# Forget-gate log-sigmoid recomputed with tokens on partitions, using PE transposes in and out of the TURNED bank

A Trainium2 kernel in raw Bass, reviewed for correctness before it was run.

## The reference

~~~python
import jax, jax.numpy as jnp
from jax import lax
import numpy as np
D_MODEL = 2048
BATCH = 1
SEQ = 256
DEPTH = 1
DEC_BATCH = 1
DEC_SEQ = 64
PAST_LEN = 128
CHUNK = 64
N_PAST_CHUNKS = 8
A_REACH = N_PAST_CHUNKS * CHUNK
HEAD_DIM = 128
H_A = 8
H_B = 8
W_A = H_A * HEAD_DIM
W_B = H_B * HEAD_DIM
REL_CLIP = 128
N_REL = 2 * REL_CLIP + 1
D_FF = 4 * D_MODEL
D_PLE = 256
Q_BLOCK = 128
RMS_EPS = 1e-6
D_IN = 3 * W_A + 3 * W_B + H_B + 2 * D_MODEL
SPLITS = [int(s) for s in np.cumsum([W_A, W_A, W_A, W_B, W_B, W_B, H_B, D_MODEL])]
SCALE = HEAD_DIM ** -0.5
NEG = -1e30
kernel_name = 'hybrid_chunkband_fox_stream_step'
def rmsnorm(x, g):
    x32 = x.astype(jnp.float32)
    y = x32 * lax.rsqrt(jnp.mean(x32 * x32, axis=-1, keepdims=True) + RMS_EPS)
    return (y * g.astype(jnp.float32)).astype(x.dtype)
def heads(t, h):
    return t.reshape(t.shape[:-1] + (h, HEAD_DIM))
def mix_inputs(h, g_mix, w_in, b_f):
    n = rmsnorm(h, g_mix)
    u = n @ w_in
    qa, ka, va, qb, kb, vb, fl, ga, gb = jnp.split(u, SPLITS, axis=-1)
    logf = jax.nn.log_sigmoid(fl.astype(jnp.float32) + b_f.astype(jnp.float32))
    return (heads(qa, H_A), heads(ka, H_A), heads(va, H_A),
            heads(qb, H_B), heads(kb, H_B), heads(vb, H_B), logf, ga, gb)
def rel_bias_lookup(table, dist):
    idx = np.clip(dist, -REL_CLIP, REL_CLIP) + REL_CLIP
    return jnp.take(table.astype(jnp.float32), jnp.asarray(idx), axis=1)
def band_attn_prompt(q, k, v, table):
    b, s, h, d = q.shape
    nc = s // CHUNK
    n_off = N_PAST_CHUNKS + 1
    qc = q.reshape(b, nc, CHUNK, h, d)
    pad = jnp.zeros((b, A_REACH, h, d), k.dtype)
    kp = jnp.concatenate([pad, k], axis=1).reshape(b, nc + N_PAST_CHUNKS, CHUNK, h, d)
    vp = jnp.concatenate([pad.astype(v.dtype), v], axis=1).reshape(b, nc + N_PAST_CHUNKS, CHUNK, h, d)
    scores = jnp.concatenate(
        [jnp.einsum('bcihd,bcjhd->bhcij', qc, kp[:, j:j + nc]) for j in range(n_off)],
        axis=-1).astype(jnp.float32) * SCALE
    kk = np.arange(n_off * CHUNK)
    k_chunk = kk // CHUNK - N_PAST_CHUNKS
    k_pos = k_chunk * CHUNK + kk % CHUNK
    q_pos = np.arange(CHUNK)
    bias = rel_bias_lookup(table, q_pos[:, None] - k_pos[None, :])
    valid = (np.arange(nc)[:, None] + k_chunk[None, :]) >= 0
    scores = jnp.where(valid[None, None, :, None, :], scores + bias[:, None], NEG)
    probs = jax.nn.softmax(scores, axis=-1).astype(v.dtype)
    out = sum(jnp.einsum('bhcij,bcjhd->bcihd', probs[..., j * CHUNK:(j + 1) * CHUNK], vp[:, j:j + nc])
              for j in range(n_off))
    return out.reshape(b, s, h, d)
def band_attn_sample(q, k_new, v_new, k_cache, v_cache, table):
    t = q.shape[1]
    L = k_cache.shape[1]
    k = jnp.concatenate([k_cache.astype(k_new.dtype), k_new], axis=1)
    v = jnp.concatenate([v_cache.astype(v_new.dtype), v_new], axis=1)
    scores = jnp.einsum('bqhd,bkhd->bhqk', q, k).astype(jnp.float32) * SCALE
    k_pos = np.concatenate([np.arange(L) - L, np.arange(t)])
    bias = rel_bias_lookup(table, np.arange(t)[:, None] - k_pos[None, :])
    probs = jax.nn.softmax(scores + bias[None], axis=-1).astype(v.dtype)
    out = jnp.einsum('bhqk,bkhd->bqhd', probs, v)
    return out, k[:, -L:], v[:, -L:]
def fox_prompt(q, k, v, logf):
    b, s, h, d = q.shape
    nb = s // Q_BLOCK
    Fk = jnp.cumsum(logf, axis=1).transpose(0, 2, 1)
    qb = q.reshape(b, nb, Q_BLOCK, h, d).transpose(1, 0, 2, 3, 4)
    Fq = Fk.reshape(b, h, nb, Q_BLOCK).transpose(2, 0, 1, 3)
    qpos = jnp.arange(s).reshape(nb, Q_BLOCK)
    kpos = jnp.arange(s)
    def block(args):
        qi, fqi, pi = args
        sc = (jnp.einsum('bqhd,bkhd->bhqk', qi, k).astype(jnp.float32) * SCALE
              + (fqi[..., None] - Fk[:, :, None, :]))
        sc = jnp.where(pi[:, None] >= kpos[None, :], sc, NEG)
        p = jax.nn.softmax(sc, axis=-1).astype(v.dtype)
        return jnp.einsum('bhqk,bkhd->bqhd', p, v)
    out = lax.map(block, (qb, Fq, qpos))
    return out.transpose(1, 0, 2, 3, 4).reshape(b, s, h, d)
def fox_sample(q, k_new, v_new, lf_new, k_cache, v_cache, lf_cache):
    t = q.shape[1]
    L = k_cache.shape[1]
    k = jnp.concatenate([k_cache.astype(k_new.dtype), k_new], axis=1)
    v = jnp.concatenate([v_cache.astype(v_new.dtype), v_new], axis=1)
    lf = jnp.concatenate([lf_cache.astype(jnp.float32), lf_new], axis=1)
    F = jnp.cumsum(lf, axis=1).transpose(0, 2, 1)
    sc = (jnp.einsum('bqhd,bkhd->bhqk', q, k).astype(jnp.float32) * SCALE
          + (F[:, :, L:, None] - F[:, :, None, :]))
    mask = (L + np.arange(t))[:, None] >= np.arange(L + t)[None, :]
    sc = jnp.where(mask[None, None], sc, NEG)
    p = jax.nn.softmax(sc, axis=-1).astype(v.dtype)
    return jnp.einsum('bhqk,bkhd->bqhd', p, v)
def finish_layer(h, oa, ob, ga, gb, ple, w_a_proj, w_b_proj, w_o, g_mlp, w_up, w_down,
                 g_ple, w_ple_gate, w_ple_proj):
    ya = oa.reshape(oa.shape[:2] + (W_A,)) @ w_a_proj
    yb = ob.reshape(ob.shape[:2] + (W_B,)) @ w_b_proj
    m = jax.nn.sigmoid(ga) * ya + jax.nn.sigmoid(gb) * yb
    h = h + m @ w_o
    a = rmsnorm(h, g_mlp) @ w_up
    h = h + jnp.square(jax.nn.relu(a)) @ w_down
    gate = jax.nn.sigmoid(rmsnorm(h, g_ple) @ w_ple_gate)
    return h + (ple.astype(h.dtype) @ w_ple_proj) * gate
def setup_inputs(seed: int = 0) -> dict:
    key = jax.random.key(seed)
    ks = jax.random.split(key, 32)
    f32 = jnp.float32
    la = min(A_REACH, PAST_LEN)
    def nrm(k, shape, scale=1.0):
        return jax.random.normal(k, shape, f32) * scale
    def gain(k, shape):
        return 1.0 + 0.05 * jax.random.normal(k, shape, f32)
    return {
        'x_prompt': nrm(ks[0], (BATCH, SEQ, D_MODEL)),
        'x_sample': nrm(ks[1], (DEC_BATCH, DEC_SEQ, D_MODEL)),
        'p_prompt': nrm(ks[2], (DEPTH, BATCH, SEQ, D_PLE)),
        'p_sample': nrm(ks[3], (DEPTH, DEC_BATCH, DEC_SEQ, D_PLE)),
        'cache_a_k': nrm(ks[4], (DEPTH, DEC_BATCH, la, H_A, HEAD_DIM)),
        'cache_a_v': nrm(ks[5], (DEPTH, DEC_BATCH, la, H_A, HEAD_DIM)),
        'cache_b_k': nrm(ks[6], (DEPTH, DEC_BATCH, PAST_LEN, H_B, HEAD_DIM)),
        'cache_b_v': nrm(ks[7], (DEPTH, DEC_BATCH, PAST_LEN, H_B, HEAD_DIM)),
        'cache_b_logf': jax.nn.log_sigmoid(3.0 + nrm(ks[8], (DEPTH, DEC_BATCH, PAST_LEN, H_B))),
        'g_mix': gain(ks[9], (DEPTH, D_MODEL)),
        'w_in': nrm(ks[10], (DEPTH, D_MODEL, D_IN), D_MODEL ** -0.5),
        'b_f': 3.0 + 0.5 * jax.random.normal(ks[11], (DEPTH, H_B), f32),
        'rel_bias': nrm(ks[12], (DEPTH, H_A, N_REL), 0.1),
        'w_a_proj': nrm(ks[13], (DEPTH, W_A, D_MODEL), W_A ** -0.5),
        'w_b_proj': nrm(ks[14], (DEPTH, W_B, D_MODEL), W_B ** -0.5),
        'w_o': nrm(ks[15], (DEPTH, D_MODEL, D_MODEL), D_MODEL ** -0.5),
        'g_mlp': gain(ks[16], (DEPTH, D_MODEL)),
        'w_up': nrm(ks[17], (DEPTH, D_MODEL, D_FF), D_MODEL ** -0.5),
        'w_down': nrm(ks[18], (DEPTH, D_FF, D_MODEL), D_FF ** -0.5),
        'g_ple': gain(ks[19], (DEPTH, D_MODEL)),
        'w_ple_gate': nrm(ks[20], (DEPTH, D_MODEL, D_MODEL), D_MODEL ** -0.5),
        'w_ple_proj': nrm(ks[21], (DEPTH, D_PLE, D_MODEL), D_PLE ** -0.5),
        'g_final': gain(ks[22], (D_MODEL,)),
    }
def reference(x_prompt, x_sample, p_prompt, p_sample, cache_a_k, cache_a_v, cache_b_k,
              cache_b_v, cache_b_logf, g_mix, w_in, b_f, rel_bias, w_a_proj, w_b_proj, w_o,
              g_mlp, w_up, w_down, g_ple, w_ple_gate, w_ple_proj, g_final):
    sa_kp, sa_vp, sb_kp, sb_vp, sb_lp = [], [], [], [], []
    sa_ks, sa_vs, sb_ks, sb_vs, sb_ls = [], [], [], [], []
    hp, hs = x_prompt, x_sample
    for i in range(DEPTH):
        qa, ka, va, qb, kb, vb, lf, ga, gb = mix_inputs(hp, g_mix[i], w_in[i], b_f[i])
        oa = band_attn_prompt(qa, ka, va, rel_bias[i])
        ob = fox_prompt(qb, kb, vb, lf)
        la = min(A_REACH, hp.shape[1])
        sa_kp.append(ka[:, -la:])
        sa_vp.append(va[:, -la:])
        sb_kp.append(kb)
        sb_vp.append(vb)
        sb_lp.append(lf)
        hp = finish_layer(hp, oa, ob, ga, gb, p_prompt[i], w_a_proj[i], w_b_proj[i], w_o[i],
                          g_mlp[i], w_up[i], w_down[i], g_ple[i], w_ple_gate[i], w_ple_proj[i])
        qa, ka, va, qb, kb, vb, lf, ga, gb = mix_inputs(hs, g_mix[i], w_in[i], b_f[i])
        oa, nka, nva = band_attn_sample(qa, ka, va, cache_a_k[i], cache_a_v[i], rel_bias[i])
        ob = fox_sample(qb, kb, vb, lf, cache_b_k[i], cache_b_v[i], cache_b_logf[i])
        sa_ks.append(nka)
        sa_vs.append(nva)
        sb_ks.append(kb)
        sb_vs.append(vb)
        sb_ls.append(lf)
        hs = finish_layer(hs, oa, ob, ga, gb, p_sample[i], w_a_proj[i], w_b_proj[i], w_o[i],
                          g_mlp[i], w_up[i], w_down[i], g_ple[i], w_ple_gate[i], w_ple_proj[i])
    y_prompt = rmsnorm(hp, g_final)
    y_sample = rmsnorm(hs, g_final)
    return (y_prompt, y_sample,
            jnp.stack(sa_kp), jnp.stack(sa_vp), jnp.stack(sb_kp), jnp.stack(sb_vp), jnp.stack(sb_lp),
            jnp.stack(sa_ks), jnp.stack(sa_vs), jnp.stack(sb_ks), jnp.stack(sb_vs), jnp.stack(sb_ls))
_drawn_inputs = setup_inputs
def setup_inputs(seed=0):
    import zlib
    import numpy as np
    out = dict(_drawn_inputs(seed))
    spreads = {}
    factors = {'cache_b_logf': 20.643, 'rel_bias': 7.67, 'g_ple': 22.38}
    for name, (base, spread) in spreads.items():
        noise = np.random.default_rng([zlib.crc32(name.encode()), seed]).standard_normal(out[name].shape)
        drawn = base * np.exp(spread * noise) if base else spread * noise
        out[name] = __import__('jax').numpy.asarray(drawn.astype(out[name].dtype))
    for name, factor in factors.items():
        out[name] = (out[name] * factor).astype(out[name].dtype)
    return out
~~~

## The kernel before

This version passed the check below.

Parts that the change does not touch are left out, as marked.

~~~python
import numpy as np
import concourse.bass as bass
from concourse import mybir
F32 = mybir.dt.float32
F32R = mybir.dt.float32r
ALU = mybir.AluOpType
ACT = mybir.ActivationFunctionType
AX_X = mybir.AxisListType.X
P = 128
D_MODEL = 2048
HEADS = 8
HD = 128
PAST = 128
NEW = 64
SEQ = 256
TOK = NEW + SEQ
KEYS = PAST + TOK
KB = D_MODEL // P
D_FF = 4 * D_MODEL
QUARTERS = D_FF // D_MODEL
D_PLE = 256
CHUNK = 64
SLAB_KB = 8
SLAB = SLAB_KB * P
SLOTS = 4
EPS = 1e-6
SCALE = HD ** -0.5
NEG = -1e30
REL_CLIP = 128
BIAS_ROW = 384
S0, S1 = 0, PAST + NEW
P0, P1, P2 = S1, S1 + P, S1 + P + SEQ
UNITS = 2 * HEADS
T_UNIT = 0
T_MERGE = T_UNIT + 3 * UNITS
T_OUT = T_MERGE + 3 * KB
T_FF = T_OUT + KB
T_PLE = T_FF + QUARTERS * 2 * KB
T_GATE = T_PLE + 2
T_END = T_GATE + KB
MIX, MLP, PLE, FINAL = range(4)
HEAD = 3
HEAD_SLABS = [2 * t for t in range(HEAD)] + [2 * t + 1 for t in range(HEAD)]
HEAD_BANKS = (2, 3, 0)
X_CHUNKS = ((0, 1), (1, 1), (2, 2), (4, 4), (8, 4), (12, 4))
HALF_BLOCKS = SLAB_KB // 2
HALF_SLAB = SLAB // 2
WF_GROUPS = 4
WF_STEP = P // WF_GROUPS
LAST_TOK = TOK - 2 * P
Y_BLOCKS = 4
HALF_KB = KB // 2
Y_PIECES = ((0, 0), (0, 1), (1, 0), (1, 1), (2, 0), (2, 1), (0, 2), (0, 3), (1, 2), (1, 3))
Y_COLS = (0, D_MODEL, 2 * D_MODEL)
Y_BANKS = (0, 1, 6, 7, 4 + (T_GATE + KB - 1) % 2)
SUM_BANKS = (2, 3, 4 + T_GATE % 2)
class Panel:
# ... lines 58 to 60 left out
    def plus(self, n):
        return Panel(self.first + n, self.stride, self.turn)
    def count(self, per=1, add=0):
        fixed = per * self.first + add
        return fixed + self.turn * (per * self.stride) if self.stride else fixed
# ... lines 66 to 68 left out
class Unit:
    def __init__(self, head, mixer):
        self.head, self.mixer = head, mixer
    def count(self, per=1, add=0):
        return self.head * (2 * per) + (per * self.mixer + add)
def hybrid_layer(nc, io):
    from contextlib import ExitStack
    with ExitStack() as ctx:
        def sb(name, shape, dt=F32):
            return ctx.enter_context(nc.sbuf_tensor(name, shape, dt))
        def sem(name):
            return ctx.enter_context(nc.semaphore(name))
        def under(name, shape, dt=F32):
            guard = nc.sbuf_tensor(name, shape, dt)
            t = guard.__enter__()
            guard.__exit__(None, None, None)
            return t
        w_raw = sb("w_raw", [P, SLOTS, SLAB])
        w_hi = sb("w_hi", [P, SLOTS, SLAB], F32R)
        w_lo = sb("w_lo", [P, SLOTS, SLAB], F32R)
        x_hi = sb("x_hi", [P, KB * TOK], F32R)
        x_lo = sb("x_lo", [P, KB * TOK], F32R)
        ple_part = under("ple_part", [P, KB * TOK])
        o_hi = sb("o_hi", [P, KB * TOK], F32R)
        o_lo = sb("o_lo", [P, KB * TOK], F32R)
        y_rows = under("y_rows", [P, 2 * D_MODEL + D_MODEL // 2])
        m_hi = sb("m_hi", [P, KB * TOK], F32R)
        wf_raw = sb("wf_raw", [P, KB * HEADS])
        wf = sb("wf", [P, KB * HEADS])
        m_lo = sb("m_lo", [P, KB * TOK], F32R)
        b_f = sb("b_f", [HEADS, 1])
        ident = sb("ident", [P, P])
        ones = sb("ones", [P, P])
        rstd = sb("rstd", [P, TOK])
        mean = sb("mean", [P, TOK])
        ssq = sb("ssq", [P, TOK])
        sq = sb("sq", [P, TOK])
        eps = sb("eps", [P, 1])
        neg_max = sb("neg_max", [P, 3])
        unused = sb("unused", [P, 1])
        exp_sum = sb("exp_sum", [P, 3])
        inv_sum = sb("inv_sum", [P, 3])
        f_query = sb("f_query", [P, 3])
        tmp = sb("tmp", [P, 6 * TOK])
        gains_h = under("gains_h", [P, 4 * KB + KB * TOK])
        gains, h = gains_h[:, 0:4 * KB], gains_h[:, 4 * KB:]
        gains_kept = sb("gains_kept", [P, 4 * KB])
        q_t = [sb(f"q_t{m}", [P, TOK]) for m in range(2)]
        k_t = [sb(f"k_t{m}", [P, KEYS]) for m in range(2)]
# ... lines 118 to 126 left out
        banks = ctx.enter_context(nc.psum_tensor("banks", [P, 8, 512], F32))
        SCORES, SAMPLE, VALUES, TURNED = 4, 5, 6, 7
        SUMS = VALUES
        GATE_BANK = 4
        FORGET = SAMPLE
        o_acc = banks[:, VALUES, 0:TOK]
        bias_rows = nc.dram_tensor("bias_rows", [HEADS, P, 2 * P], F32).ap()
        f_rows = nc.dram_tensor("f_rows", [HEADS, KEYS], F32).ap()
        def blk(t, n, count=1):
            return t[:, bass.ds(n * TOK, count * TOK)]
        def tm(n, count=1):
            return tmp[:, n * TOK:(n + count) * TOK]
        def squares(c):
            return ple_part[:, c * 4 * TOK:(c + 1) * 4 * TOK]
        def gain(which, n):
            return gains[:, bass.ds(n + which * KB, 1)]
        def f32(ap):
            return ap.bitcast(F32)
        s_slab = [sem(f"slab_loaded{i}") for i in range(SLOTS)]
        s_whi = sem("slab_hi_ready")
        s_wlo = sem("slab_lo_ready")
        s_mul = sem("slab_multiplied")
        s_acc = sem("acc_read")
        s_x = [sem(f"x_chunk_loaded{i}") for i in range(len(X_CHUNKS))]
        s_half = [sem(f"first_half_slab_loaded{i}") for i in range(HEAD)]
        s_half_hi = sem("first_half_slab_hi_ready")
        s_half_lo = sem("first_half_slab_lo_ready")
        s_wf = sem("forget_weights_loaded")
        s_wf_g = sem("forget_weights_gained")
        s_fmul = sem("forget_parts_multiplied")
        s_fcopy = sem("forget_parts_copied")
        s_fadd = sem("forget_parts_added")
        s_facc = sem("forget_logits_read")
        s_forget = sem("forget_inputs_loaded")
        s_h = sem("h_loaded")
        s_const = sem("constants_ready")
        s_zero = sem("pads_zeroed")
        s_eps = sem("eps_ready")
        s_xhi = sem("x_hi_ready")
        s_xlo = sem("x_split")
        s_ohi = sem("o_hi_ready")
        s_olo = sem("o_split")
        s_mhi = sem("m_hi_ready")
        s_mlo = sem("m_split")
        s_sq = sem("square_ready")
        s_ssq = sem("square_sum_ready")
        s_sqp = sem("square_sums_cleared")
        s_sqa = sem("x_squares_scalar")
        s_sqd = sem("x_squares_added")
        s_sum = sem("token_sum_ready")
        s_row_root = sem("row_roots_ready")
        s_row_rstd = sem("row_rstd_ready")
# ... lines 179 to 216 left out
        s_pass = sem("wait_passed")
        def acc_count(t, add=1):
            return t.count(1, add - (2 if t.first >= T_GATE else 0))
        def token_half(t, half):
# ... lines 221 to 239 left out
        @block.sync
        def _(sp):
            def load_x(c):
                first, blocks = X_CHUNKS[c]
                cols = slice(first * TOK, (first + blocks) * TOK)
                sp.dma_start(h[:, cols], io["x_t"][:, cols]).then_inc(s_x[c], 16)
            def load_slab(s, slot):
                sp.dma_start(w_raw[:, slot, :], s).then_inc(s_slab[slot], 16)
            w = io["w_slabs"]
            sp.dma_start(gains_h[:, 0:4 * KB + TOK], io["gains_x"]).then_inc(s_x[0], 16)
            load_x(1)
            sp.dma_start(w_raw[:, 1, 0:HALF_SLAB], w[1][:, 0:HALF_SLAB]).then_inc(s_half[1], 16)
            load_x(3)
            for s in range(HEAD):
                sp.dma_start(w_raw[:, s, HALF_SLAB:SLAB], w[s][:, HALF_SLAB:SLAB]).then_inc(s_slab[s], 16)
            load_x(4)
            load_slab(w[3], 3)
            load_x(5)
            sp.dma_start(b_f[:, :], io["b_f"]).then_inc(s_forget, 16)
            sp.dma_start(logf[:, 0:PAST], io["logf_cache_t"]).then_inc(s_forget, 16)
            slabs = 2 * T_END
            first = SLOTS + (slabs - SLOTS) % SLOTS
            for s in range(SLOTS, first):
                sp.wait_ge(s_wlo, s - SLOTS + 1)
                load_slab(w[s], s % SLOTS)
            with sp.Fori(0, (slabs - first) // SLOTS) as i:
                for j in range(SLOTS):
                    s = first + j
                    split = sp.snap(i * SLOTS + (s - SLOTS + 1))
                    sp.wait_ge(s_wlo, split)
                    load_slab(w[bass.ds(i * SLOTS + s, 1)].rearrange("a p n -> (a p) n"), s % SLOTS)
            for pair in range(len(Y_PIECES) // 2):
                rows, group = Y_PIECES[2 * pair]
                cols = slice(group * Y_BLOCKS * P, (group + 2) * Y_BLOCKS * P)
                src = y_rows[:, Y_COLS[rows] + cols.start:Y_COLS[rows] + cols.stop]
                sp.wait_ge(s_scaled[0], pair + 1)
                sp.wait_ge(s_scaled[1], pair + 1)
                dst = io["y"][rows * P:rows * P + P, cols] if rows < 2 else io["y_last"]
                sp.dma_start(dst, src).then_inc(s_stored, 16)
            sp.wait_ge(s_stored, 16 * (len(Y_PIECES) // 2))
        @block.tensor
        def _(pe):
            def multiply(t, hi, lo, ready=None, value=None, bank_read=False, second=None, between=None, base=0):
                pe_bank = base + t.half
                if bank_read:
# ... lines 285 to 303 left out
            def token_sums(n, value):
                pe.wait_ge(s_ssq, value)
                nc.tensor.matmul(banks[:, SUMS, 0:TOK], ones[:, :], ssq[:, :], start=True, stop=True).then_inc(s_sum, 1)
            def scores(u):
                m = u.mixer
                q, k, v = q_t[m], k_t[m], v_t[m]
                pe.wait_ge(s_acc, u.count(3, T_UNIT + 3))
                pe.wait_ge(s_ld[m], u.head * 80 + 80)
                after(pe, s_logit, u.count(2))
                nc.tensor.matmul(banks[:, SCORES, 0:P], q[:, NEW:NEW + P], k[:, S1:S1 + P], start=True, stop=True)
                nc.tensor.matmul(banks[:, SCORES, P:P + SEQ], q[:, NEW + P:TOK], k[:, S1:KEYS], start=True, stop=True)
                nc.tensor.matmul(banks[:, SAMPLE, S0:S1], q[:, 0:P], k[:, 0:S1], start=True, stop=True).then_inc(s_score, 1)
            def turn(u):
                pe.wait_ge(s_prob, u.count(3, 2))
                after(pe, s_tcopy, u.count())
                b = banks[:, TURNED, 0:3 * P]
                nc.tensor.transpose(b[:, 0:P], probs[:, P0:P1], ident[:, :])
                nc.tensor.transpose(b[:, P:2 * P], probs[:, P1:P1 + P], ident[:, :])
                nc.tensor.transpose(b[:, 2 * P:3 * P], probs[:, P1 + P:P2], ident[:, :]).then_inc(s_turn, 1)
            def attend(u):
                pe.wait_ge(s_tcopy, u.count(1, 1))
                pe.wait_ge(s_sturned, u.count(1, 1))
                pe.wait_ge(s_vrows, u.count(1, 1))
                after(pe, s_olo, u.count())
                vc = v_cache[u.mixer]
                new, first, second = (v_rows[:, j * HD:(j + 1) * HD] for j in range(3))
                nc.tensor.matmul(o_acc[:, 0:NEW], vc[:, :], probs_t[:, 0:NEW], start=True, stop=False)
                nc.tensor.matmul(o_acc[:, 0:NEW], new, probs_t[:, NEW:P], start=False, stop=True)
                nc.tensor.matmul(o_acc[:, NEW:TOK], first, probs_t[:, P:3 * P], start=True, stop=False)
                nc.tensor.matmul(o_acc[:, NEW + P:TOK], second, probs_t[:, 3 * P:4 * P], start=False, stop=True).then_inc(s_pv, 1)
            def mix_in(t, between=None, bank_read=False):
                multiply(t, x_hi, x_lo, between=between, bank_read=bank_read)
            def unit(t, earlier, before, turned=None):
                mix_in(t)
                if earlier:
                    attend(earlier)
                scores(before)
                mix_in(t.plus(1))
                mix_in(t.plus(2), between=turned)
            def merge(t, first=False):
                multiply(t, o_hi, o_lo, s_olo if first else None, UNITS, second=2 + t.half)
            def head_step(t, k, slot):
                out = banks[:, HEAD_BANKS[t], 0:TOK]
                ws, xs = slice(k % SLAB_KB * P, (k % SLAB_KB + 1) * P), slice(k * TOK, (k + 1) * TOK)
                nc.tensor.matmul(out, w_hi[:, slot, ws], x_hi[:, xs], start=k == 0, stop=False)
                nc.tensor.matmul(out, w_hi[:, slot, ws], x_lo[:, xs], start=False, stop=False)
                return nc.tensor.matmul(out, w_lo[:, slot, ws], x_hi[:, xs], start=False, stop=k == KB - 1)
            def forget_parts():
                for first in range(0, KB, WF_GROUPS):
# ... lines 353 to 369 left out
                        mm = head_step(t, k, t)
                    if first:
                        mm.then_inc(s_mul, 1)
            pe.wait_ge(s_wf_g, 1)
            pe.wait_ge(s_x[len(X_CHUNKS) - 1], 16)
            forget_parts()
            for t in range(HEAD):
                s = HEAD + t
                for k in range(SLAB_KB, KB):
                    if t == 0:
                        pe.wait_ge(s_xlo, k + 1)
                    if k == SLAB_KB:
                        pe.wait_ge(s_wlo, s + 1)
                    mm = head_step(t, k, s % SLOTS)
                mm.then_inc(s_mul, 1)
            pe.wait_ge(s_const, 3)
            token_sums(0, 1)
            mix_in(Panel(T_UNIT + 3))
            pe.wait_ge(s_facc, 1)
            scores(Unit(0, 0))
            mix_in(Panel(T_UNIT + 4))
            mix_in(Panel(T_UNIT + 5))
            turn(Unit(0, 0))
            unit(Panel(T_UNIT + 6), Unit(0, 0), Unit(0, 1))
            unit(Panel(T_UNIT + 9), Unit(0, 1), Unit(1, 0))
            with pe.Fori(2, HEADS - 1) as i:
                t = Panel(T_UNIT, 6, i)
                unit(t, Unit(i - 1, 0), Unit(i - 1, 1))
                unit(t.plus(3), Unit(i - 1, 1), Unit(i, 0))
            unit(Panel(T_MERGE - 6), Unit(HEADS - 2, 0), Unit(HEADS - 2, 1))
            unit(Panel(T_MERGE - 3), Unit(HEADS - 2, 1), Unit(HEADS - 1, 0), lambda: turn(Unit(HEADS - 1, 0)))
            last = Unit(HEADS - 1, 1)
            def last_scores():
                attend(Unit(HEADS - 1, 0))
                scores(last)
            mix_in(Panel(T_MERGE), between=last_scores)
            mix_in(Panel(T_MERGE + 1), between=lambda: turn(last))
            attend(last)
            merge(Panel(T_MERGE + 2), first=True)
            mix_in(Panel(T_MERGE + 3))
            mix_in(Panel(T_MERGE + 4))
# ... lines 411 to 441 left out
            for s in range(4):
# ... lines 443 to 455 left out
                mm.then_inc(s_mul, 1)
            def gate(t, between=None):
                multiply(t, x_hi, x_lo, between=between, base=GATE_BANK)
            pe.wait_ge(s_pread, 3)
# ... lines 460 to 464 left out
            def turn_piece(n):
                rows, group = Y_PIECES[n]
                for j in range(Y_BLOCKS):
# ... lines 468 to 471 left out
                    else:
                        nc.tensor.transpose(out, tokens_of(h, rows, block + HALF_KB), ident[:, :])
                        tr = nc.tensor.transpose(out[0:LAST_TOK], tokens_of(h, rows, block)[:, P - LAST_TOK:P], ident[:, :])
                tr.then_inc(s_turned_y, 1)
            ready_pieces = len(Y_BANKS) - 1
            pe.wait_ge(s_ssq, 3 * KB)
# ... lines 478 to 506 left out
        def _(act):
# ... lines 508 to 522 left out
            def load_unit(u):
# ... lines 524 to 529 left out
                if m == 0:
                    rows = head(bias_rows)
                    act.dma_start(bias[0][:, 0:S1], rows[:, 0:S1]).then_inc(s_ld[0], 16)
                    act.dma_start(bias[0][:, P0:P1], rows[:, P:2 * P]).then_inc(s_ld[0], 16)
                    act.dma_start(bias[0][:, P1:P2], rows[:, :]).then_inc(s_ld[0], 16)
                else:
                    after(act, s_bias[1], i * 3)
                    act.dma_start(f_keys[:, :], f_rows[bass.ds(i, 1), :].broadcast_to([P, KEYS])).then_inc(s_ld[1], 16)
                    act.dma_start(f_query[:, 1:3], bass.AP(tensor=f_rows.tensor, offset=i * KEYS + S1,
                                                           ap=[[1, P], [P, 2]]),
                                  allow_slow_non_contiguous=True).then_inc(s_ld[1], 16)
                    act.dma_start(f_query[0:NEW, 0:1], bass.AP(tensor=f_rows.tensor, offset=i * KEYS + PAST,
                                                               ap=[[1, NEW], [1, 1]]),
                                  allow_slow_non_contiguous=True).then_inc(s_ld[1], 16)
                act.dma_start(k_t[m][:, 0:PAST], head(io["k_cache_t"][m])).then_inc(s_ld[m], 16)
                act.dma_start(v_cache[m][:, :], head(io["v_cache"][m])).then_inc(s_ld[m], 16)
            def store_kv(u):
                m, i = u.mixer, u.head
                act.wait_ge(s_acc, u.count(3, T_UNIT + 3))
                for j, src in ((0, k_t[m][:, PAST:KEYS]), (1, v_t[m][:, NEW:NEW + TOK])):
                    out = io["kv_t"][2 * m + j][bass.ds(i, 1)].rearrange("a p n -> (a p) n")
# ... lines 551 to 557 left out
            def copy_turned(u, number):
                act.wait_ge(s_turn, number)
                after(act, s_pv, u.count())
                nc.scalar.activation(probs_t[:, P:4 * P], banks[:, TURNED, 0:3 * P], ACT.Copy).then_inc(s_tcopy, 1)
            def split_output(u):
                stand(act, s_pv, u.count(1, 1))
                nc.scalar.activation(blk(o_hi, u.head + HEADS * u.mixer), o_acc, ACT.Copy).then_inc(s_ohi, 1)
            act.dma_start(w_raw[:, 0, 0:HALF_SLAB], io["w_slabs"][0][:, 0:HALF_SLAB]).then_inc(s_half[0], 16)
            first, blocks = X_CHUNKS[2]
            cols = slice(first * TOK, (first + blocks) * TOK)
            act.dma_start(h[:, cols], io["x_t"][:, cols]).then_inc(s_x[2], 16)
            act.dma_start(w_raw[:, 2, 0:HALF_SLAB], io["w_slabs"][2][:, 0:HALF_SLAB]).then_inc(s_half[2], 16)
            act.dma_start(wf_raw[:, :], io["w_forget"]).then_inc(s_wf, 16)
            act.wait_ge(s_const, 3)
            ready_root()
            def split_x(c):
                first, blocks = X_CHUNKS[c]
                act.wait_ge(s_x[c], 16)
                for n in range(first, first + blocks):
                    nc.scalar.activation(blk(x_hi, n), blk(h, n), ACT.Copy, scale=gain(MIX, n)).then_inc(s_xhi, 1)
            def split_first_half(s):
                act.wait_ge(s_half[s], 16)
# ... lines 580 to 598 left out
            square(2)
            square(3)
            split_slab(5)
            rel = io["rel_rows"]
            act.dma_start(bias_rows, bass.AP(tensor=rel.tensor, offset=P - 1, ap=[[BIAS_ROW, HEADS], [-1, P], [1, 2 * P]])).then_inc(s_brow, 16)
            act.dma_start(io["rolled"][0], io["cache_a_k"][PAST - CHUNK:PAST, :]).then_inc(s_out, 16)
            act.dma_start(io["rolled"][1], io["cache_a_v"][PAST - CHUNK:PAST, :]).then_inc(s_out, 16)
            split_weights(Panel(3))
            act.wait_ge(s_fmul, 1)
            for g in range(1, WF_GROUPS):
                nc.scalar.activation(tm(2 + g)[0:HEADS], banks[g * WF_STEP:g * WF_STEP + HEADS, FORGET, 0:TOK], ACT.Copy).then_inc(s_fcopy, 1)
            root(1)
            act.wait_ge(s_xlo, KB)
            act.wait_ge(s_ssq, 1)
            act.wait_ge(s_brow, 16)
            load_unit(Unit(0, 0))
            split_weights(Panel(4))
            act.wait_ge(s_fdve, 3)
            nc.scalar.activation(tm(3)[0:HEADS], tm(2)[0:HEADS], ACT.Exp, scale=-1.0).then_inc(s_fact, 1)
            split_weights(Panel(5))
            store_kv(Unit(0, 0))
            exps(Unit(0, 0))
            act.wait_ge(s_fdve, 4)
            nc.scalar.activation(tm(5)[0:HEADS], tm(4)[0:HEADS], ACT.Ln).then_inc(s_fact, 1)
            split_weights(Panel(6))
            act.wait_ge(s_fdve, 14)
            act.dma_start(f_rows, f_sum[0:HEADS, :]).then_inc(s_fst, 16)
            act.dma_start(io["logf_t"], logf[:, PAST:KEYS]).then_inc(s_out, 16)
            split_weights(Panel(7), (0,))
            copy_turned(Unit(0, 0), 1)
            act.wait_ge(s_fst, 16)
            load_unit(Unit(0, 1))
            split_weights(Panel(7), (1,))
            def unit(t, earlier, before, this, whole=False):
                split_weights(t.plus(2))
                split_output(earlier)
                store_kv(before)
                exps(before)
                load_unit(this)
                split_weights(t.plus(3))
                split_weights(t.plus(4), (0,))
                if whole:
                    copy_turned(before, 2)
                split_weights(t.plus(4), (1,))
# ... lines 643 to 650 left out
            def sigmoid(t, src, dst):
                act.wait_ge(s_acc, acc_count(t))
                nc.scalar.activation(tm(dst), tm(src), ACT.Sigmoid).then_inc(s_gate, 1)
            def merged(n):
                stand(act, s_merged, n + 1)
                nc.scalar.activation(blk(m_hi, n), tm(4), ACT.Copy).then_inc(s_mhi, 1)
            def merge(t, n):
                split_weights(t.plus(2))
# ... lines 659 to 681 left out
            act.wait_ge(s_kv[1], 32 * HEADS)
            act.dma_start(h[:, :], io["x_t"]).then_inc(s_h, 16)
            with act.Fori(1, KB // 2) as i:
                t = Panel(T_MERGE, 6, i)
                merge(t, i * 2)
                merge(t.plus(3), i * 2 + 1)
            def residual(t, n, which):
                stand(act, s_acc, acc_count(t))
                nc.scalar.activation(blk(x_hi, n), blk(h, n), ACT.Copy, scale=gain(which, n)).then_inc(s_xhi, 1)
            with act.Fori(0, KB // 2) as i:
                for j in range(2):
# ... lines 693 to 695 left out
            def hidden(t, number, n):
                split_weights(t.plus(2))
                stand(act, s_sqr, number + 1)
                nc.scalar.activation(blk(o_hi, n), tm(1), ACT.Copy).then_inc(s_ohi, 1)
            act.wait_ge(s_mul, 2 * T_FF)
            act.wait_ge(s_xlo, 2 * KB)
            act.dma_start(tm(4, 2), io["p_t"]).then_inc(s_p, 16)
            ready_root()
            split_weights(Panel(T_FF + 2))
            root(2)
            act.wait_ge(s_sqr, 1)
            nc.scalar.activation(blk(o_hi, 0), tm(1), ACT.Copy).then_inc(s_ohi, 1)
            act.wait_ge(s_p, 16)
            nc.scalar.activation(m_hi[:, 0:2 * TOK], tm(4, 2), ACT.Copy).then_inc(s_mhi, 1)
            hidden(Panel(T_FF + 1), 1, 1)
            with act.Fori(1, KB // 2) as i:
# ... lines 712 to 763 left out
        def _(dve):
# ... lines 765 to 807 left out
            def split_output(u):
                dve.wait_ge(s_ohi, u.count(1, 1))
                n = u.head + HEADS * u.mixer
                nc.vector.tensor_tensor(blk(o_lo, n), o_acc, f32(blk(o_hi, n)), ALU.subtract).then_inc(s_olo, 1)
            def by_block(t, first, count, stride, at):
                return t[:, first:first + count * stride].rearrange("p (n c) -> p n c", n=count)[:, :, at:at + 32]
            def turn_values(u, rows=range(4)):
                if 0 in rows:
                    after(dve, s_pv, u.count())
                    dve.wait_ge(s_acc, u.count(3, T_UNIT + 3))
                for i in rows:
                    for j in range(4):
                        src = by_block(v_t[u.mixer][32 * i:32 * i + 32], 0, 3, P, 32 * j)
                        tr = nc.vector.transpose(by_block(v_rows[32 * j:32 * j + 32], 0, 3, P, 32 * i), src)
                if 3 in rows:
                    tr.then_inc(s_vrows, 1)
            def turn_prompt(u):
                dve.wait_ge(s_prob, u.count(3, 2))
                after(dve, s_pv, u.count())
                for i in range(4):
                    for j in range(4):
                        src = by_block(probs[32 * i:32 * i + 32], P0, 3, P, 32 * j)
                        tr = nc.vector.transpose(by_block(probs_t[32 * j:32 * j + 32], P, 3, P, 32 * i), src)
                tr.then_inc(s_tcopy, 1)
            def turn_sample(u):
                dve.wait_ge(s_prob, u.count(3, 3))
                after(dve, s_pv, u.count())
                for i in range(NEW // 32):
                    for j in range(4):
                        src = by_block(probs[32 * i:32 * i + 32, 32 * j:32 * j + P], 0, 2, NEW, 0)
                        tr = nc.vector.transpose(by_block(probs_t[32 * j:32 * j + 32], 0, 2, NEW, 32 * i), src)
                tr.then_inc(s_sturned, 1)
            def split_slab(s):
                dve.wait_ge(s_whi, s + 1)
                nc.vector.tensor_tensor(w_lo[:, s % SLOTS, :], w_raw[:, s % SLOTS, :], f32(w_hi[:, s % SLOTS, :]), ALU.subtract).then_inc(s_wlo, 1)
            nc.vector.memset(f32(blk(m_lo, 8, 2)[:, 0:512]), 0.0).then_inc(s_idle, 1)
            nc.vector.memset(exp_sum[:, :], 1.0).then_inc(s_zero, 1)
# ... lines 845 to 849 left out
            def split_first_half(s):
                dve.wait_ge(s_half_hi, s + 1)
                nc.vector.tensor_tensor(w_lo[:, s, 0:HALF_SLAB], w_raw[:, s, 0:HALF_SLAB], f32(w_hi[:, s, 0:HALF_SLAB]),
                                        ALU.subtract).then_inc(s_half_lo, 1)
            split_first_half(0)
            dve.wait_ge(s_x[0], 16)
# ... lines 856 to 861 left out
            for s in range(HEAD):
                dve.wait_ge(s_whi, s + 1)
                nc.vector.tensor_tensor(w_lo[:, s, HALF_SLAB:SLAB], w_raw[:, s, HALF_SLAB:SLAB], f32(w_hi[:, s, HALF_SLAB:SLAB]),
                                        ALU.subtract).then_inc(s_wlo, 1)
            split_x(4)
            split_slab(3)
            dve.wait_ge(s_wf, 16)
            nc.vector.tensor_tensor(wf[:, :].rearrange("p (k c) -> p k c", c=HEADS), wf_raw[:, :].rearrange("p (k c) -> p k c", c=HEADS),
                                    gains[:, MIX * KB:(MIX + 1) * KB].unsqueeze(2).broadcast_to([P, KB, HEADS]), ALU.mult).then_inc(s_wf_g, 1)
            split_x(5)
            dve.wait_ge(s_sqa, 2)
            nc.vector.tensor_tensor(squares(0), squares(0), squares(1), ALU.add).then_inc(s_sqd, 1)
            split_slab(4)
            dve.wait_ge(s_sqa, 4)
            nc.vector.tensor_tensor(squares(2), squares(2), squares(3), ALU.add).then_inc(s_sqd, 1)
            dve.wait_ge(s_sqd, 2)
            nc.vector.tensor_tensor(squares(0), squares(0), squares(2), ALU.add).then_inc(s_sqd, 1)
            split_slab(5)
            dve.wait_ge(s_sqd, 3)
            nc.vector.tensor_tensor(blk(ple_part, 0, 2), blk(ple_part, 0, 2), blk(ple_part, 2, 2), ALU.add).then_inc(s_sqd, 1)
            dve.wait_ge(s_sqd, 4)
            nc.vector.tensor_tensor(ssq[:, :], blk(ple_part, 0), blk(ple_part, 1), ALU.add).then_inc(s_ssq, 1)
            split_weights(Panel(3))
            inverse_rms(1)
            def head_sum(t):
                dve.wait_ge(s_mul, HEAD + t + 1)
                return banks[:, HEAD_BANKS[t], 0:TOK]
            lf = [tm(n)[0:HEADS] for n in range(6)]
            dve.wait_ge(s_fadd, 2)
            nc.vector.tensor_tensor(lf[1], banks[0:HEADS, FORGET, 0:TOK], lf[3], ALU.add).then_inc(s_facc, 1)
            dve.wait_ge(s_facc, 1)
            nc.vector.tensor_tensor(lf[0], lf[1], rstd[0:HEADS, :], ALU.mult).then_inc(s_facc, 1)
            dve.wait_ge(s_xlo, KB)
            dve.wait_ge(s_ssq, 1)
            dve.wait_ge(s_fmul, 1)
            for m in range(2):
                nc.vector.memset(v_t[m][:, 0:NEW], 0.0).then_inc(s_zero, 1)
            evacuate(Panel(T_UNIT), Unit(0, 0), 0, head_sum(0))
            evacuate(Panel(T_UNIT + 1), Unit(0, 0), 1, head_sum(1))
            split_weights(Panel(4), (0,))
            evacuate(Panel(T_UNIT + 2), Unit(0, 0), 2, head_sum(2))
            def step(ins, n):
                ins.then_inc(s_fdve, 1)
                dve.wait_ge(s_fdve, n)
            dve.wait_ge(s_facc, 2)
            dve.wait_ge(s_forget, 32)
            step(nc.vector.tensor_scalar(lf[1], lf[0], b_f[:, 0:1], None, ALU.add), 1)
            step(nc.vector.scalar_tensor_tensor(out=lf[2], in0=lf[1], scalar=-1.0, in1=lf[1], op0=ALU.mult, op1=ALU.max), 2)
            step(nc.vector.memset(sq[0:HEADS, 0:SEQ], 1.0), 3)
            split_weights(Panel(4), (1,))
            dve.wait_ge(s_fact, 1)
            step(nc.vector.tensor_scalar(lf[4], lf[3], 1.0, None, ALU.add), 4)
            step(nc.vector.tensor_scalar(lf[0], lf[4], -1.0, None, ALU.add), 5)
            step(nc.vector.tensor_scalar(lf[2], lf[0], 1e-30, None, ALU.max), 6)
            step(nc.vector.reciprocal(lf[2], lf[2]), 7)
            logits(Unit(0, 0))
            evacuate(Panel(T_UNIT + 3), Unit(0, 1), 0)
            split_weights(Panel(5), (0,))
            invert(Unit(0, 0))
            split_weights(Panel(5), (1,))
            dve.wait_ge(s_fact, 2)
            step(nc.vector.tensor_tensor(lf[5], lf[5], lf[2], ALU.mult), 8)
            step(nc.vector.tensor_tensor(lf[5], lf[5], lf[3], ALU.mult), 9)
            step(nc.vector.scalar_tensor_tensor(out=lf[0], in0=lf[0], scalar=0.0, in1=lf[3], op0=ALU.is_equal, op1=ALU.mult), 10)
            step(nc.vector.tensor_tensor(lf[5], lf[5], lf[0], ALU.add), 11)
            step(nc.vector.scalar_tensor_tensor(out=logf[:, PAST:KEYS], in0=lf[1], scalar=0.0, in1=lf[5], op0=ALU.min, op1=ALU.subtract), 12)
            one = sq[0:HEADS, 0:SEQ]
            step(nc.vector.tensor_tensor_scan(f_sum[0:HEADS, 0:S1], one[:, 0:S1], logf[:, 0:S1], 0.0, ALU.mult, ALU.add), 13)
            step(nc.vector.tensor_tensor_scan(f_sum[0:HEADS, S1:KEYS], one, logf[:, S1:KEYS], 0.0, ALU.mult, ALU.add), 14)
            evacuate(Panel(T_UNIT + 4), Unit(0, 1), 1)
            split_weights(Panel(6))
            evacuate(Panel(T_UNIT + 5), Unit(0, 1), 2)
            dve.wait_ge(s_zero, 3)
            turn_values(Unit(0, 0))
            turn_sample(Unit(0, 0))
            split_weights(Panel(7))
            def unit(t, earlier, before, this, whole=False):
                evacuate(t, this, 0)
                split_weights(t.plus(2), (0,))
                split_output(earlier)
                logits(before)
                split_weights(t.plus(2), (1,))
                invert(before)
                turn_values(before)
                evacuate(t.plus(1), this, 1)
                split_weights(t.plus(3), (0,))
                if not whole:
                    turn_prompt(before)
                split_weights(t.plus(3), (1,))
# ... lines 951 to 961 left out
            def gate_logits(t, dst, base=0):
                nc.vector.tensor_tensor(tm(dst), summed(t, base), rstd[:, :], ALU.mult).then_inc(s_acc, 1)
            def merge(t, n):
                acc = summed(t)
                dve.wait_ge(s_gate, n * 2 + 2)
                nc.vector.tensor_tensor(tm(4), acc, tm(1), ALU.mult).then_inc(s_branch, 1)
                nc.vector.tensor_tensor(tm(5), banks[:, 2 + t.half, 0:TOK], tm(3), ALU.mult).then_inc(s_acc, 1)
                dve.wait_ge(s_branch, n + 1)
                dve.wait_ge(s_acc, acc_count(t))
                nc.vector.tensor_tensor(tm(4), tm(4), tm(5), ALU.add).then_inc(s_merged, 1)
                dve.wait_ge(s_mhi, n + 1)
                nc.vector.tensor_tensor(blk(m_lo, n), tm(4), f32(blk(m_hi, n)), ALU.subtract).then_inc(s_mlo, 1)
            def merge_all(t, n):
                gate_logits(t, 0)
# ... lines 976 to 1000 left out
            def add_to_h(t, n):
                nc.vector.tensor_tensor(blk(h, n), summed(t), blk(h, n), ALU.add).then_inc(s_acc, 1)
            dve.wait_ge(s_h, 16)
            with dve.Fori(0, KB // 2) as i:
# ... lines 1005 to 1009 left out
            def hidden(t, number, n):
                acc = summed(t)
                nc.vector.scalar_tensor_tensor(out=tm(0), in0=acc, scalar=0.0, in1=rstd[:, :],
                                               op0=ALU.max, op1=ALU.mult).then_inc(s_acc, 1)
                dve.wait_ge(s_ohi, number + (UNITS + 1))
                nc.vector.tensor_tensor(blk(o_lo, n), tm(1), f32(blk(o_hi, n)), ALU.subtract).then_inc(s_olo, 1)
            inverse_rms(2)
            hidden(Panel(T_FF), 0, 0)
            split_weights(Panel(T_FF + 2))
            dve.wait_ge(s_mhi, KB + 1)
            nc.vector.tensor_tensor(m_lo[:, 0:2 * TOK], tm(4, 2), f32(m_hi[:, 0:2 * TOK]), ALU.subtract).then_inc(s_mlo, 2)
            hidden(Panel(T_FF + 1), 1, 1)
            split_weights(Panel(T_FF + 3))
# ... lines 1023 to 1162 left out
def kernel(**inputs):
# ... lines 1164 to 1217 left out
    io = {n: nc.dram_tensor("in_" + n, v.shape, F32, kind="ExternalInput").ap() for n, v in arrays.items()}
    io |= {n: nc.dram_tensor("out_" + n, s, F32, kind="ExternalOutput").ap() for n, s in outputs.items()}
# ... lines 1220 to 1236 left out
~~~

## The change

The log-sigmoid of the forget logits ran on 8 partitions by 320 columns, so each Vector and Scalar step paid for 320 elements per lane. The change transposes the logits on the tensor engine into 128 partitions by 24 columns (three token windows of eight heads). The bias add and the whole log-sigmoid chain run there, and the result is transposed back to `logf` for the two scans. Some weight splits and the first unit's logits are moved to fill the new waits.

~~~diff
--- before.py
+++ after.py
@@ -95,9 +95,10 @@
         m_hi = sb("m_hi", [P, KB * TOK], F32R)
         wf_raw = sb("wf_raw", [P, KB * HEADS])
         wf = sb("wf", [P, KB * HEADS])
         m_lo = sb("m_lo", [P, KB * TOK], F32R)
-        b_f = sb("b_f", [HEADS, 1])
+        b_f = sb("b_f", [P, HEADS])
+        lf_cols = sb("lf_cols", [P, 6 * 3 * HEADS])
         ident = sb("ident", [P, P])
         ones = sb("ones", [P, P])
         rstd = sb("rstd", [P, TOK])
         mean = sb("mean", [P, TOK])
@@ -141,8 +142,15 @@
         def gain(which, n):
             return gains[:, bass.ds(n + which * KB, 1)]
         def f32(ap):
             return ap.bitcast(F32)
+        LF_TOKENS = (0, P, TOK - P)
+        def lf_col(n):
+            return lf_cols[:, n * 3 * HEADS:(n + 1) * 3 * HEADS]
+        def lf_turned():
+            return banks[:, TURNED, 0:3 * HEADS]
+        def lf_back():
+            return banks[0:HEADS, TURNED, P:P + TOK]
         s_slab = [sem(f"slab_loaded{i}") for i in range(SLOTS)]
         s_whi = sem("slab_hi_ready")
         s_wlo = sem("slab_lo_ready")
         s_mul = sem("slab_multiplied")
@@ -156,8 +164,10 @@
         s_fmul = sem("forget_parts_multiplied")
         s_fcopy = sem("forget_parts_copied")
         s_fadd = sem("forget_parts_added")
         s_facc = sem("forget_logits_read")
+        s_fturn = sem("forget_logits_turned")
+        s_fback = sem("forget_logs_turned_back")
         s_forget = sem("forget_inputs_loaded")
         s_h = sem("h_loaded")
         s_const = sem("constants_ready")
         s_zero = sem("pads_zeroed")
@@ -254,9 +264,10 @@
                 sp.dma_start(w_raw[:, s, HALF_SLAB:SLAB], w[s][:, HALF_SLAB:SLAB]).then_inc(s_slab[s], 16)
             load_x(4)
             load_slab(w[3], 3)
             load_x(5)
-            sp.dma_start(b_f[:, :], io["b_f"]).then_inc(s_forget, 16)
+            bf = io["b_f"]
+            sp.dma_start(b_f[:, :], bass.AP(tensor=bf.tensor, offset=0, ap=[[0, P], [1, HEADS]])).then_inc(s_forget, 16)
             sp.dma_start(logf[:, 0:PAST], io["logf_cache_t"]).then_inc(s_forget, 16)
             slabs = 2 * T_END
             first = SLOTS + (slabs - SLOTS) % SLOTS
             for s in range(SLOTS, first):
@@ -330,8 +341,19 @@
                 nc.tensor.matmul(o_acc[:, 0:NEW], vc[:, :], probs_t[:, 0:NEW], start=True, stop=False)
                 nc.tensor.matmul(o_acc[:, 0:NEW], new, probs_t[:, NEW:P], start=False, stop=True)
                 nc.tensor.matmul(o_acc[:, NEW:TOK], first, probs_t[:, P:3 * P], start=True, stop=False)
                 nc.tensor.matmul(o_acc[:, NEW + P:TOK], second, probs_t[:, 3 * P:4 * P], start=False, stop=True).then_inc(s_pv, 1)
+            def turn_forget():
+                pe.wait_ge(s_facc, 2)
+                for n, first in enumerate(LF_TOKENS):
+                    out = lf_turned()[:, n * HEADS:(n + 1) * HEADS]
+                    tr = nc.tensor.transpose(out, tm(0)[0:HEADS, first:first + P], ident[0:HEADS, 0:HEADS])
+                tr.then_inc(s_fturn, 1)
+            def turn_forget_back():
+                pe.wait_ge(s_fdve, 12)
+                for n, first in enumerate(LF_TOKENS):
+                    tr = nc.tensor.transpose(lf_back()[:, first:first + P], lf_col(1)[:, n * HEADS:(n + 1) * HEADS], ident[:, :])
+                tr.then_inc(s_fback, 1)
             def mix_in(t, between=None, bank_read=False):
                 multiply(t, x_hi, x_lo, between=between, bank_read=bank_read)
             def unit(t, earlier, before, turned=None):
                 mix_in(t)
@@ -384,12 +406,14 @@
                 mm.then_inc(s_mul, 1)
             pe.wait_ge(s_const, 3)
             token_sums(0, 1)
             mix_in(Panel(T_UNIT + 3))
-            pe.wait_ge(s_facc, 1)
+            turn_forget()
             scores(Unit(0, 0))
             mix_in(Panel(T_UNIT + 4))
+            turn_forget_back()
             mix_in(Panel(T_UNIT + 5))
+            pe.wait_ge(s_fdve, 13)
             turn(Unit(0, 0))
             unit(Panel(T_UNIT + 6), Unit(0, 0), Unit(0, 1))
             unit(Panel(T_UNIT + 9), Unit(0, 1), Unit(1, 0))
             with pe.Fori(2, HEADS - 1) as i:
@@ -613,16 +637,16 @@
             act.wait_ge(s_brow, 16)
             load_unit(Unit(0, 0))
             split_weights(Panel(4))
             act.wait_ge(s_fdve, 3)
-            nc.scalar.activation(tm(3)[0:HEADS], tm(2)[0:HEADS], ACT.Exp, scale=-1.0).then_inc(s_fact, 1)
+            nc.scalar.activation(lf_col(3), lf_col(2), ACT.Exp, scale=-1.0).then_inc(s_fact, 1)
             split_weights(Panel(5))
             store_kv(Unit(0, 0))
             exps(Unit(0, 0))
             act.wait_ge(s_fdve, 4)
-            nc.scalar.activation(tm(5)[0:HEADS], tm(4)[0:HEADS], ACT.Ln).then_inc(s_fact, 1)
+            nc.scalar.activation(lf_col(5), lf_col(4), ACT.Ln).then_inc(s_fact, 1)
             split_weights(Panel(6))
-            act.wait_ge(s_fdve, 14)
+            act.wait_ge(s_fdve, 15)
             act.dma_start(f_rows, f_sum[0:HEADS, :]).then_inc(s_fst, 16)
             act.dma_start(io["logf_t"], logf[:, PAST:KEYS]).then_inc(s_out, 16)
             split_weights(Panel(7), (0,))
             copy_turned(Unit(0, 0), 1)
@@ -902,20 +926,23 @@
             evacuate(Panel(T_UNIT + 2), Unit(0, 0), 2, head_sum(2))
             def step(ins, n):
                 ins.then_inc(s_fdve, 1)
                 dve.wait_ge(s_fdve, n)
-            dve.wait_ge(s_facc, 2)
+            split_weights(Panel(4), (1,))
+            lf = [lf_col(n) for n in range(6)]
+            def heads(t):
+                return t.rearrange("p (n h) -> p n h", h=HEADS)
+            step(nc.vector.memset(sq[0:HEADS, 0:SEQ], 1.0), 1)
+            dve.wait_ge(s_fturn, 1)
             dve.wait_ge(s_forget, 32)
-            step(nc.vector.tensor_scalar(lf[1], lf[0], b_f[:, 0:1], None, ALU.add), 1)
-            step(nc.vector.scalar_tensor_tensor(out=lf[2], in0=lf[1], scalar=-1.0, in1=lf[1], op0=ALU.mult, op1=ALU.max), 2)
-            step(nc.vector.memset(sq[0:HEADS, 0:SEQ], 1.0), 3)
-            split_weights(Panel(4), (1,))
+            step(nc.vector.tensor_tensor(heads(lf[1]), heads(lf_turned()), b_f[:, :].unsqueeze(1).broadcast_to([P, 3, HEADS]), ALU.add), 2)
+            step(nc.vector.scalar_tensor_tensor(out=lf[2], in0=lf[1], scalar=-1.0, in1=lf[1], op0=ALU.mult, op1=ALU.max), 3)
+            logits(Unit(0, 0))
             dve.wait_ge(s_fact, 1)
             step(nc.vector.tensor_scalar(lf[4], lf[3], 1.0, None, ALU.add), 4)
             step(nc.vector.tensor_scalar(lf[0], lf[4], -1.0, None, ALU.add), 5)
             step(nc.vector.tensor_scalar(lf[2], lf[0], 1e-30, None, ALU.max), 6)
             step(nc.vector.reciprocal(lf[2], lf[2]), 7)
-            logits(Unit(0, 0))
             evacuate(Panel(T_UNIT + 3), Unit(0, 1), 0)
             split_weights(Panel(5), (0,))
             invert(Unit(0, 0))
             split_weights(Panel(5), (1,))
@@ -923,14 +950,17 @@
             step(nc.vector.tensor_tensor(lf[5], lf[5], lf[2], ALU.mult), 8)
             step(nc.vector.tensor_tensor(lf[5], lf[5], lf[3], ALU.mult), 9)
             step(nc.vector.scalar_tensor_tensor(out=lf[0], in0=lf[0], scalar=0.0, in1=lf[3], op0=ALU.is_equal, op1=ALU.mult), 10)
             step(nc.vector.tensor_tensor(lf[5], lf[5], lf[0], ALU.add), 11)
-            step(nc.vector.scalar_tensor_tensor(out=logf[:, PAST:KEYS], in0=lf[1], scalar=0.0, in1=lf[5], op0=ALU.min, op1=ALU.subtract), 12)
+            step(nc.vector.scalar_tensor_tensor(out=lf[1], in0=lf[1], scalar=0.0, in1=lf[5], op0=ALU.min, op1=ALU.subtract), 12)
+            evacuate(Panel(T_UNIT + 4), Unit(0, 1), 1)
+            split_weights(Panel(6), (0,))
+            dve.wait_ge(s_fback, 1)
+            step(nc.vector.tensor_copy(logf[:, PAST:KEYS], lf_back()), 13)
             one = sq[0:HEADS, 0:SEQ]
-            step(nc.vector.tensor_tensor_scan(f_sum[0:HEADS, 0:S1], one[:, 0:S1], logf[:, 0:S1], 0.0, ALU.mult, ALU.add), 13)
-            step(nc.vector.tensor_tensor_scan(f_sum[0:HEADS, S1:KEYS], one, logf[:, S1:KEYS], 0.0, ALU.mult, ALU.add), 14)
-            evacuate(Panel(T_UNIT + 4), Unit(0, 1), 1)
-            split_weights(Panel(6))
+            step(nc.vector.tensor_tensor_scan(f_sum[0:HEADS, 0:S1], one[:, 0:S1], logf[:, 0:S1], 0.0, ALU.mult, ALU.add), 14)
+            step(nc.vector.tensor_tensor_scan(f_sum[0:HEADS, S1:KEYS], one, logf[:, S1:KEYS], 0.0, ALU.mult, ALU.add), 15)
+            split_weights(Panel(6), (1,))
             evacuate(Panel(T_UNIT + 5), Unit(0, 1), 2)
             dve.wait_ge(s_zero, 3)
             turn_values(Unit(0, 0))
             turn_sample(Unit(0, 0))
~~~

## The check

The check is the build for the chip, then a run in the instruction-level simulator with its race detector on. The run must end, and the outputs must be finite and agree with the reference within bounds. The ways it can end:

A. it passes
B. a data race: two accesses to the same memory (SBUF, PSUM or DRAM) that nothing orders, a PSUM bank conflict among them
C. a semaphore race: a wait that different increments can meet, or an increment or clear that is not ordered with a wait and can change what the wait sees
D. deadlock or hang: instructions wait on each other for ever, whether the build finds the cycle, the simulator stops, or the run times out
E. NaN or inf turns up in an output or on the way
F. wrong values: finite, but they differ from the reference by more than the check allows
G. a read of memory that was never written or still holds another tile's data, or an access out of bounds
H. the build refuses the kernel: no space, an operand or instruction that the hardware rules do not allow, or a check of the builder such as low-precision accumulation
I. the chip stops the program with an error

## The review, before the run

The riskiest part is the sharing of PSUM bank 7 (`TURNED`) by three users.

- PE writes columns 0:24 in `turn_forget`, and DVE reads them in step 2 after `dve.wait_ge(s_fturn, 1)`.
- PE writes columns 128:448 on partitions 0:8 only after `pe.wait_ge(s_fdve, 12)`, ten steps after that read. DVE copies them out in step 13 after `s_fback`.
- `turn(Unit(0, 0))` rewrites columns 0:384 after `pe.wait_ge(s_fdve, 13)`, which is that copy's completion. ACT reads the bank only after `s_turn`.
- The visible panel products of this phase use banks 0 to 3; scores use 4 and 5, and sums and values use 6. No bank conflict remains.

**SAMPLE/FORGET bank 5.** The old `pe.wait_ge(s_facc, 1)` before `scores` is replaced by `s_facc >= 2` inside `turn_forget`, which is stronger.

**tm(0).** DVE writes it with the second `s_facc` increment, and PE waits for 2. Later DVE writes to `tm(0)` follow the `s_fturn` wait, so the removal of DVE's own `s_facc` wait leaves no hole.

**lf_cols.**
- ACT reads column group 2 after `s_fdve >= 3`, and step 3 writes it. DVE overwrites it in step 6, after `s_fact >= 1`.
- Group 4 is written in step 4, and Ln waits for 4. Group 5 is read after `s_fact >= 2`.
- Group 1 is final at step 12, which is what PE waits for. Nothing writes it afterwards.

**Counts of s_fdve.** The steps are memset 1, bias 2, abs 3, four arithmetic steps 4 to 7, five steps 8 to 12, copy 13 and scans 14 and 15. ACT's store of `f_sum` and `logf` now waits for 15. All increments come from DVE, each followed by its own wait.

**Deadlock.**
- PE reaches `turn_forget` after panel 3, whose slabs 6 and 7 DVE split earlier. `s_facc` 2 also precedes every new DVE wait.
- `logits(Unit(0, 0))` now precedes the `s_fact` wait. It needs `scores`, which needs `s_acc >= 3` and `s_ld[0] >= 80`. ACT issued those loads before `split_weights(Panel(4))`.
- ACT's Exp needs step 3, which is before `logits`. `exps` needs `logits`, and Ln needs step 4.
- `turn_forget_back` sits after panel 4, so `evacuate(Panel(T_UNIT + 4))` can pass before `s_fback`. Slab 12 reuses slot 0, which slab 8 in panel 4 frees.
- Panel 5 needs slabs 10 and 11 and the evacuation of panel 3, all done by step 12. ACT splits both slabs of panel 6 before it waits for 15. No cycle is found.

**Shapes and coverage.**
- `LF_TOKENS` is (0, 128, 192), so the windows cover 0 to 319, and tokens 192 to 255 appear twice with equal values.
- The return transposes overwrite the overlap in PE order. The passing final-output code also overwrites part of a transpose with another one.
- The inward identity is 8 by 8 for K=8; the outward one is 128 by 128. Both `lf_turned` and `lf_back` are fully written before they are read.
- Step 2 has a single PSUM input, and its column order n*8+h agrees with the bias broadcast.

**Bias DMA.** The zero-step source reads eight contiguous floats, and DVE still waits for both loads with `s_forget >= 32`.

**sq.** The memset moves from step 3 to step 1 in DVE order, and the scans still follow it.

**Numerics.** The formula is unchanged elementwise: the exp argument is at most 0, the reciprocal is floored at 1e-30 and the e-only correction is kept. Transposes move fp32 values.

**Least trusted: SBUF space.** `lf_cols` adds 576 bytes per partition and `b_f` grows from 4 to 32 bytes. The visible tensors come to about 193.9 thousand bytes, and the hidden ones should add 18 to 20 thousand. The Trainium skill's SBUF page gives about 208 KiB usable (212,992 bytes), so room may be tight. The usual sharing, such as `f_sum` over `f_keys`, would leave several hundred bytes. The new tensor lies between `m_lo` and `ident`, outside the overlaid regions, since `y_rows` is exactly the size of `m_hi`.

Chances: A 0.87, B 0.03, C 0.01, D 0.02, E 0.01, F 0.02, G 0.01, H 0.03, I 0.00.

Forecast: A

## The result

The version passed the check. It also gave the right result on a Trainium2 chip.

## An earlier try

An earlier version of this change failed with a data race:

~~~text
PsumBankConflict: PSUM bank conflict (core 0): PE WRITE(banks) and the earlier DVE READ(banks) both use PSUM bank 7, partitions 0-31, and nothing orders them: the earlier instruction is DVE instruction #70 and engine PE is only synchronized with DVE instructions through #67. Two engines may not access one 2048-byte PSUM bank within the same 32-partition quadrant at the same time, reads included and whether or not their bytes overlap (here partitions 0-7 on DVE and 0-127 on PE): the bank is one single-ported RAM per partition and the hardware does not arbitrate. On trn2 the NEFF runs to completion and NRT reports TRAINIUM_NC_ERROR_TYPE_PSUM_COLLISION (NRT_EXEC_COMPLETED_WITH_ERR, code 1004), a colliding read can return corrupted data and a colliding Activation or DVE write is mostly dropped; measured for every pairing of a PE write, an Activation read or write and a DVE read or write in one block, clean across quadrants and across banks. Order the two with a semaphore wait, or put them on different banks. (neuron-cc's scheduler fences such pairs, in a pass concourse does not run; Tile serializes the accesses to each PSUM bank.)
[cut]
~~~

From that version to this one:

~~~diff
--- before.py
+++ after.py
@@ -406,18 +406,19 @@
                 mm.then_inc(s_mul, 1)
             pe.wait_ge(s_const, 3)
             token_sums(0, 1)
             mix_in(Panel(T_UNIT + 3))
             turn_forget()
             scores(Unit(0, 0))
             mix_in(Panel(T_UNIT + 4))
             turn_forget_back()
             mix_in(Panel(T_UNIT + 5))
+            pe.wait_ge(s_fdve, 13)
             turn(Unit(0, 0))
             unit(Panel(T_UNIT + 6), Unit(0, 0), Unit(0, 1))
             unit(Panel(T_UNIT + 9), Unit(0, 1), Unit(1, 0))
             with pe.Fori(2, HEADS - 1) as i:
                 t = Panel(T_UNIT, 6, i)
                 unit(t, Unit(i - 1, 0), Unit(i - 1, 1))
                 unit(t.plus(3), Unit(i - 1, 1), Unit(i, 0))
             unit(Panel(T_MERGE - 6), Unit(HEADS - 2, 0), Unit(HEADS - 2, 1))
             unit(Panel(T_MERGE - 3), Unit(HEADS - 2, 1), Unit(HEADS - 1, 0), lambda: turn(Unit(HEADS - 1, 0)))
~~~

## Which parts matter

Each of these was run through the same check:

- the change without its part at lines 388 to 617 (from `pe.wait_ge(s_facc, 1)`) of the kernel before: deadlocked ("DeadlockException: Deadlock detected! / simulate(): machine quiescent with 41 timeline(s) still parked — deadlock: /   core 0 I-3394: parked on SemWait { wait: SyncWait { sync_type: semaphore, id: 157, ant_name: Some("forget_step_vector"), wait_mode: sem_ge_imm, wait_value: Some(3), wait_reg: None }, receive_overhead_ns: 8 }")
- the change without its part at lines 622 to 911 (from `nc.scalar.activation(tm(5)[0:HEADS], tm(4)[0:HEADS], ACT.Ln).then_inc(`) of the kernel before: was refused by the build ("AssertionError: tensor_scalar scalar1 partition size mismatch: AP[0] has 128 partitions, AP[1] has 8 partitions /   line 1246, in kernel: hybrid_layer(nc, io) /   line 787, in hybrid_layer: @block.vector")

## Why

The change adds two uses of PSUM bank 7 before `turn(Unit(0, 0))` writes it. `turn_forget` writes 24 columns, DVE reads them in step 2, and `turn_forget_back` writes columns 128:448 on partitions 0:8. DVE then reads those in step 13, `tensor_copy(logf[:, PAST:KEYS], lf_back())`.

**Step 2 read against the return write.** `turn_forget_back` opens with `pe.wait_ge(s_fdve, 12)`. Step 2 is one of the twelve `step` increments that DVE makes one at a time, so the read is complete. The same wait makes group 1 of `lf_cols` final, because step 12 rewrites `lf[1]` in place. A count of 11 would have let PE read it during that rewrite (not run).

**Step 13 read against `turn`.** The earlier try settles this. Without `pe.wait_ge(s_fdve, 13)` it failed with a bank 7 conflict: a PE write on partitions 0-127 against a DVE read on partitions 0-7. The last DVE instruction that PE had been synchronized with was #67, and the read was #70.

`turn` itself waits for `s_prob` at `u.count(3, 2)`, which is 2 for unit (0, 0), and its `after(pe, s_tcopy, u.count())` has count 0. Neither covers step 13. The wait for 12 stops short of step 13: between steps 12 and 13 DVE issues an evacuation and a weight split. The added wait is the only difference between the two versions.

**The added wait closes no cycle.** PE reaches it after the products of panels 4 and 5. Between steps 12 and 13, DVE needs `s_fback`, the product of panel 4 for `evacuate(Panel(T_UNIT + 4), ...)`, and the first slab of panel 6. PE issues `turn_forget_back` and panel 4 before its wait. Panel 5 is evacuated only after step 15. The run ended, which agrees.

**`s_fturn` is a link in a chain.** With the lines 388 to 617 part left out, `turn_forget` is never called. In code order DVE does step 1, then waits for `s_fturn`, then does steps 2 and 3. ACT waits for step 3 before Exp. The report shows one wait parked on `forget_step_vector` at 3. That fits this chain, though the definition of `s_fdve` and the other 40 parked timelines are not printed.

**Layout.** With the lines 622 to 911 part left out, the old bias add meets the new `b_f`, and the build refuses 128 partitions against 8. The new `b_f` does not build with the old bias add. That run says nothing about ordering.

**`scores` and bank 5.** `FORGET` is `SAMPLE`. The dropped wait for `s_facc` 1 is replaced by `s_facc` 2 in `turn_forget`, which stands before `scores`.

**Overlapping windows.** `LF_TOKENS` is (0, 128, 192), so tokens 192 to 255 are written back twice. Both values come from the same elementwise steps, so overwriting is harmless. Had the third transpose added to the second, those logs would have doubled. The correct outputs rule that out here.

**Store count.** ACT waits for 15, the second scan. Leaving it at 14 would have let the `f_rows` DMA start before that scan was done (not run in isolation).

The evidence does not settle which of the other waits have slack, or how much SBUF is left beyond the fact that the build accepted the kernel.

## On a chip

This version also ran on a Trainium2 chip and gave the right result. That does not cover timings or inputs that the run did not meet. The Trainium skill's PSUM page says that the hardware does not arbitrate two engines on one bank and quadrant, and that such a run completes with an error and can return wrong data. The wait for step 13 in the code is what keeps `turn` out of that case.

## The review in hindsight

The forecast of A was right. The deciding step was the first list: the review put three users on bank 7 and closed each hand-over with a line. The last one, "`turn(Unit(0, 0))` rewrites columns 0:384 after `pe.wait_ge(s_fdve, 13)`, which is that copy's completion", names the wait whose absence made the earlier try race. It treated the bank as one resource and did not excuse accesses by their columns.

Its deadlock pass also named the right relation, that `turn_forget_back` follows panel 4 and DVE evacuates that panel before waiting for `s_fback`. It did not name the wait for 13 there, but its lines on slab 12, on panel 5 and on the slabs of panel 6 bear on what must happen before that wait can pass, and they hold.

The review called bank 7 the riskiest part but gave its least trust to SBUF space. The build took the kernel, so that doubt was not borne out. It was a fair one to leave open, with some of the tensors not visible.

## What to carry to other kernels

When a PSUM bank gets a new temporary use, list every access to the bank in time order across engines and find a wait for each change of engine, including the hand-over to the old user that follows. A wait that covers the producer's data does not cover a later read by the same engine: here a wait for step 12 was present and the read was step 13. After adding such a wait, check that what the awaited engine needs first is issued before the wait. The Trainium skill's PSUM page gives the unit to reason in: bank and 32-partition quadrant, whichever bytes are touched.
